# A change to a kernel

A Trainium2 kernel in Tile. Each change is traced through the code before it is run; then its result is given, and at the end why.

## The inputs

From the reference program:

~~~python
D_MODEL = 1024
BATCH = 1
SEQ = 128
DEPTH = 2
DEC_BATCH = 1
DEC_SEQ = 512
PAST_LEN = 128
GRID_W = 64
N_AH_LAYERS = (DEPTH + 1) // 2
N_ML_LAYERS = DEPTH // 2
A_HEADS = 4
A_KV_HEADS = 2
A_GROUP = A_HEADS // A_KV_HEADS
A_HEAD_DIM = 128
A_Q = A_HEADS * A_HEAD_DIM
A_KV = A_KV_HEADS * A_HEAD_DIM
Q_BLOCK = 128
ROPE_THETA = 10000.0
HY_CH = D_MODEL // 2
HY_BANDS = 8
HY_EMB = 1 + 2 * HY_BANDS
HY_W = 64
HY_TARGET = 1e-2
HY_FAST_PCT = 0.3
HY_SLOW_PCT = 1.5
HY_MAX_DECAY = math.log(HY_TARGET) / HY_FAST_PCT
HY_MIN_DECAY = math.log(HY_TARGET) / HY_SLOW_PCT
AH_IN = A_Q + 2 * A_KV + 3 * HY_CH
AH_OUT = A_Q + HY_CH
ML_HEADS = 8
ML_HEAD_DIM = D_MODEL // ML_HEADS
ML_W = ML_HEADS * ML_HEAD_DIM
ML_IN = 4 * ML_W + 4 * ML_HEADS
ML_CHUNK = 64
D_FF = 2816
NORM_EPS = 1e-6
NEG_BIG = -1e30
kernel_name = 'hybrid_diffusion_step'
~~~

The reference program's inputs, by name, type and shape:

~~~text
x_prompt: float32 [1, 128, 1024]
x_sample: float32 [1, 512, 1024]
cache_attn_k: float32 [1, 1, 128, 2, 128]
cache_attn_v: float32 [1, 1, 128, 2, 128]
state_mlstm_C: float32 [1, 1, 2, 8, 128, 128]
state_mlstm_n: float32 [1, 1, 2, 8, 128]
state_mlstm_m: float32 [1, 1, 2, 8]
c: float32 [1, 1024]
c_ctx: float32 [1024]
w_mod: float32 [2, 1024, 6144]
b_mod: float32 [2, 6144]
norm_mix_pre: float32 [2, 1024]
norm_mix_post: float32 [2, 1024]
norm_ffn_pre: float32 [2, 1024]
norm_ffn_post: float32 [2, 1024]
ffn_w_up: float32 [2, 1024, 5632]
ffn_conv_w: float32 [2, 3, 5632]
ffn_conv_b: float32 [2, 5632]
ffn_w_down: float32 [2, 2816, 1024]
ah_w_in: float32 [1, 1024, 2560]
ah_w_out: float32 [1, 1024, 1024]
attn_q_norm: float32 [1, 128]
attn_k_norm: float32 [1, 128]
hy_conv_w: float32 [1, 3, 1536]
hy_conv_b: float32 [1, 1536]
hy_w1: float32 [1, 17, 64]
hy_b1: float32 [1, 64]
hy_w2: float32 [1, 64, 64]
hy_b2: float32 [1, 64]
hy_w3: float32 [1, 64, 1024]
hy_b3: float32 [1, 1024]
hy_sin_freq: float32 [1, 2, 64]
hy_skip: float32 [1, 512]
ml_w_in: float32 [1, 1024, 4128]
ml_b_gates: float32 [1, 32]
ml_conv_w: float32 [1, 3, 2048]
ml_conv_b: float32 [1, 2048]
ml_head_norm: float32 [1, 1024]
ml_w_out: float32 [1, 1024, 1024]
~~~

## The kernel

This version passes the check below. Parts that the changes do not touch are left out, as marked.

~~~python
import math
from contextlib import ExitStack
import numpy as np
import concourse.bass as bass
import concourse.tile as tile
from concourse import mybir
from concourse._compat import with_exitstack
F32 = mybir.dt.float32
FR = mybir.dt.float32r
I32 = mybir.dt.int32
BF = mybir.dt.bfloat16
AF = mybir.ActivationFunctionType
ALU = mybir.AluOpType
AX = mybir.AxisListType
P = 128
D = 1024
KT = D // P
LS, LP = 512, 128
T = LS + LP
# ... lines 20 to 28 left out
HC = 512
HE = 17
HW = 64
# ... lines 32 to 49 left out
class Order:
# ... lines 51 to 64 left out
        self.slots = {k: [0.0] * n for k, n in self.cap.items()}
# ... lines 66 to 68 left out
        self.after = None
# ... lines 70 to 125 left out
    def side_after(self, *aps):
        self.after = self.avail(aps)
    def side_free(self, ap):
        self.after = self.last[ap.name][0]
    def spawn(self, gen, after=(), low=0.0, lead=None, urgent=False):
# ... lines 131 to 139 left out
        return t if all(k in self.ready for k in r) else None
# ... lines 141 to 176 left out
        assert w is not None, [(x[1].__name__, x[2]) for x in self.sides]
# ... lines 178 to 201 left out
    def gave(self, kind, ap):
        self.slots[kind].append(self.last[ap.name][0])
class Lane:
    def __init__(self, od, engine, key):
        self.od, self.engine, self.key = od, engine, key
    def cost(self, op, outs, ins, accum):
# ... lines 208 to 211 left out
        one = lambda a: a.free_size() == 1 and n > 1
# ... lines 213 to 253 left out
    def __init__(self, run, src=None, prep=None, hold=False, keys=(), away=False):
        self.run, self.src, self.prep, self.hold, self.keys = run, src, prep, hold, keys
# ... lines 256 to 262 left out
def hybrid_step(ctx: ExitStack, tc: tile.TileContext, A: dict, O: dict):
    od = Order()
# ... lines 265 to 270 left out
    rp = ctx.enter_context(tc.tile_pool(name="rp", bufs=11))
# ... lines 272 to 275 left out
    def const(shape, name, src=None, dt=F32):
# ... lines 277 to 280 left out
    def page(name, dt=F32):
        return pp.tile([P, 648], dt, tag="pg", name=name)
    def row(name, dt=F32):
        return rp.tile([P, D], dt, tag="row", name=name)
    def small(name, n, dt=F32):
        return sp.tile([P, 8], dt, tag="sm", name=name)[:, :n]
    def mm(name):
        t = mmp.tile([P, 1024], F32, tag="mm", name=name)
        od.got("mm", t)
        return t
    def aux(name):
        t = auxp.tile([P, 512], F32, tag="aux", name=name)
        od.got("aux", t)
        return t
    def MM(out, lhsT, rhs, start=True, stop=True):
        r = nc.tensor.matmul(out, lhsT, rhs, start=start, stop=stop)
        n = 1
        for d in rhs.shape[1:]:
            n *= d
        k = lhsT.shape[0] / P
        if rhs.dtype == FR:
            od.issue("PE", max(57.0, 0.4453 * n + 4.0), [out], [lhsT, rhs], 162.0, n / 2.4 * k)
        else:
            od.issue("PE", 2 * max(112.0, n / 1.2 + 4.0), [out], [lhsT, rhs], 165.0, n / 0.6 * k)
# ... lines 305 to 315 left out
    def V(name, i=0, n=1, p0=0, p1=P):
        o = VEC[name][0]
        return vec[p0:p1, o + i : o + i + n]
    def split(h, l, src, eng=None, copy=nc.scalar.copy):
        copy(h, src)
        (eng or nc.vector).tensor_tensor(l, src, h.bitcast(F32), op=ALU.subtract)
# ... lines 322 to 348 left out
    def fm_task(src, act, name, evac, needs=()):
# ... lines 350 to 358 left out
    def fm_head(specs, act, needs_a, needs_b):
# ... lines 360 to 372 left out
        def late(n):
            def run(w):
                m, o = n - n % 2, n % 2 * 512
                own = OWN and n == n_ - 1 and not o
                if own:
                    pl = st[m][:, 512:1024]
                else:
                    od.take("aux")
                    pl = aux(specs[n][1] + "l")
# ... lines 382 to 430 left out
    def tm_tasks(lhs, src, nk, groups, name, finish, prep=None, needs=lambda k, g: (), single=False, tail=False, own=None, stay=(), whole=False):
        out, held, away = [], {}, set()
        def cols(w, c):
# ... lines 434 to 436 left out
        def group(g, order):
            tiles, pss = groups[g], {}
# ... lines 439 to 510 left out
        for ps, c0, c1 in parts:
            nc.scalar.activation(z[:, c0:c1], ps, AF.Identity, bias=V(bname, m), scale=w(1))
        for ps, c0, c1 in parts:
# ... lines 514 to 525 left out
    def mod_shift(l, s, pt, bias):
# ... lines 527 to 530 left out
        src = m if bias else pt3
# ... lines 532 to 544 left out
        while len(early["tiles"]) < min(n, len(early["blocks"])):
            q = len(early["tiles"])
# ... lines 547 to 549 left out
            early["tiles"].append(t)
    def mod_early(l, s, whole):
# ... lines 552 to 565 left out
        def make(n, k):
            src = A["w_mod"][l, k * 256 : (k + 1) * 256, s * D + n * 512 : s * D + n * 512 + 512]
            src = src.rearrange("(j p) c -> p j c", p=P)
# ... lines 569 to 571 left out
            def run(w):
# ... lines 573 to 576 left out
                parts, c = ([early["tiles"][q]], sc) if whole else (w, scr)
# ... lines 578 to 593 left out
    def mod_section(l, s):
        def finish():
            yield
            if s not in (2, 5) and (l, s) in NOFOLD:
                yield "aux"
                pt = aux(f"modt{l}{s}")
                for k in range(KT):
                    for g in range(2):
                        MM(pt[:, 2 * k + g : 2 * k + g + 1], acc[g][:, k * P : (k + 1) * P], ones[:, 0:1])
                mod_shift(l, s, pt, True)
                return
            if s not in (2, 5):
                t, a, b = mw.tile([P, D], F32, tag="mw", name=f"modf{l}{s}"), slice(0, 64), slice(64, P)
# ... lines 607 to 611 left out
                od.side_after(t)
# ... lines 613 to 616 left out
                for k in range(KT):
                    MM(pt[:, 2 * k : 2 * k + 2], t[:, k * P : (k + 1) * P], V("half", 0, 2))
                mod_shift(l, s, pt, True)
                return
            for g in range(2):
                t = row(f"gate{l}{s}{g}")
# ... lines 623 to 625 left out
                od.side_after(low)
                for n in range(2):
                    c = slice(n * 512, n * 512 + 512)
                    yield "aux"
                    pb = aux(f"modp{l}{s}{g}{n}")
                    MM(pb, onesr, h[:, c], True, False)
                    MM(pb, onesr, low[:, c], False, True)
                    nc.vector.tensor_tensor(t[:, c], pb, gain[:, c], op=ALU.mult)
                    od.gave("aux", pb)
# ... lines 635 to 641 left out
        acc = [row(f"acc{l}{s}{g}") for g in range(2)]
        prod = None
        if (l, s) in PAGES:
            prod = [(page(f"modp{l}{s}{n}")[:, 0:512], slice(n * 512, n * 512 + 512)) for n in range(2)]
        elif (l, s) not in WHOLE:
            prod = [(row(f"modp{l}{s}"), slice(0, D))]
        if s in (2, 5):
# ... lines 649 to 652 left out
            gain = row(f"modn{l}{s}")
            src = A["post_mix" if s == 2 else "post_ffn"][l : l + 1, :]
            nc.sync.dma_start(gain, src.broadcast_to([P, D]))
        for k in range(KT):
            if k + 1 < KT:
# ... lines 658 to 660 left out
                w.append(load(k + 1))
            od.side_after(w[k])
            yield
            if k == 1 and s in (2, 5):
                for g, eng in enumerate((nc.vector, nc.gpsimd)):
# ... lines 666 to 672 left out
            else:
                nc.vector.scalar_tensor_tensor(acc[0], w[k], c[:, 0:1], acc[0], op0=ALU.mult, op1=ALU.add)
                for t, a in prod or [(w[k], slice(0, D))]:
                    nc.scalar.mul(t, w[k][:, a], c[:, 1:2])
                    nc.gpsimd.tensor_tensor(acc[1][:, a], acc[1][:, a], t, op=ALU.add)
        od.side_after(*acc)
        yield
        yield from finish()
# ... lines 681 to 686 left out
    def mod_chain(sections, keys):
        yield list(keys)
        for l, s in sections:
            yield from mod_section(l, s)
# ... lines 691 to 700 left out
    def pre_norm(xs, tiles, l, s, act, name, key, xn, pages):
        n = len(tiles)
        ss = small(name + "ss", n)
        for j, i in enumerate(tiles):
            od.side_after(xs[i])
# ... lines 706 to 709 left out
        for c in (slice(0, 512), slice(512, D)):
            for j, i in enumerate(tiles):
# ... lines 712 to 716 left out
        sh, gs = mods[l, s], mods[l, s + 1]
        t0 = tiles[0] * P
        runs = [(max(a, t0), min(b, t0 + n * P), g) for a, b, g in ((0, LS, 0), (LS, T, 1))]
        od.side_after(*[xn[i][:, 0:512] for i in tiles])
        yield
        for k in range(KT):
            yield "aux"
            ps = aux(f"{name}t{k}")
            for j, i in enumerate(tiles):
# ... lines 726 to 730 left out
            for a, b, g in runs:
                if a < b and k % 2 == 0:
                    nc.vector.tensor_scalar(y[:, a - t0 : b - t0], ps[:, a - t0 : b - t0], gs[:, k, g : g + 1],
                                            sh[:, k, g : g + 1], op0=ALU.mult, op1=ALU.add)
                elif a < b:
                    nc.scalar.activation(y[:, a - t0 : b - t0], ps[:, a - t0 : b - t0], AF.Identity,
                                         bias=sh[:, k, g : g + 1], scale=gs[:, k, g : g + 1])
            od.gave("aux", ps)
            c = slice(t0, t0 + n * P)
            split(h[:, c], low[:, c], y, nc.gpsimd if k % 2 else nc.vector,
                  nc.vector.tensor_copy if k % 2 else nc.scalar.copy)
# ... lines 742 to 745 left out
    def first_norm(xs, xT, tiles, junk):
        ss = small(f"x{tiles[0]}ss", len(tiles))
        for j, i in enumerate(tiles):
            od.side_after(xs[i])
# ... lines 750 to 753 left out
        for j, i in enumerate(tiles):
            nc.vector.tensor_scalar(xs[i], xs[i], r[:, j : j + 1], None, op0=ALU.mult)
        for i in tiles:
            od.side_after(xs[i])
# ... lines 758 to 761 left out
            for k in range(KT):
                (nc.vector.tensor_copy if i % 2 else nc.scalar.copy)(
                    xT[k][:, i * P : (i + 1) * P], ps[:, k * P : (k + 1) * P])
            od.gave("mm", ps)
            yield 0
            od.ready.add(("xT", i))
    def first_mod(xT, act):
        yield [("xT", i) for i in range(NTT)] + [("mod", 0, 0), ("mod", 0, 1)]
        sh, gs = mods[0, 0], mods[0, 1]
        act = act()
        for k in range(KT):
            y = xT[k]
            nc.vector.tensor_scalar(y[:, 0:LS], y[:, 0:LS], gs[:, k, 0:1], sh[:, k, 0:1], op0=ALU.mult, op1=ALU.add)
            nc.scalar.activation(y[:, LS:T], y[:, LS:T], AF.Identity, bias=sh[:, k, 1:2], scale=gs[:, k, 1:2])
# ... lines 776 to 783 left out
    def boundary(pss, tiles, l, s, xs, nxt, name, key, pages=None):
# ... lines 785 to 791 left out
        for j, i in enumerate(tiles):
            if nxt is not None and i >= ROWS:
                t[i] = mw.tile([P, D], F32, tag="mw", name=f"{name}t{i}")
            else:
                t[i] = row(f"{name}t{i}")
            nc.scalar.activation(junk, pss[i], AF.Square, accum_out=ss[:, j : j + 1])
            nc.vector.tensor_tensor(t[i], pss[i], mods[l, s, 0 if i < 4 else 1], op=ALU.mult)
            od.gave("mm", pss[i])
            yield 0
        od.side_after(ss)
        yield
        r = rsqrt(ss, n, 1.0 / D, name)
        for j, i in enumerate(tiles):
# ... lines 805 to 810 left out
        yield from pre_norm(xs, tiles, l + (s == 5), 3 if s == 2 else 0, nxt, name + "n", key, t, pages)
    def finish_last(pss, tiles, l, xs):
        i, j = tiles
        ss, v = small("lss", 3), small("lv", 2)
        ti, tj = row("lti"), row("ltj")
        junk = page("lj").bitcast(BF)[:, 0:D]
        yield [("mod", l, 5)]
        H = [slice(0, 512), slice(512, 1024)]
        gi, gj = (mods[l, 5, 0 if x < 4 else 1] for x in tiles)
        nc.scalar.activation(junk, pss[i], AF.Square, accum_out=ss[:, 0:1])
        nc.vector.tensor_tensor(ti, pss[i], gi, op=ALU.mult)
        for c in range(2):
            nc.scalar.activation(junk[:, H[c]], pss[j][c], AF.Square, accum_out=ss[:, c + 1 : c + 2])
            if c == 0:
                nc.vector.tensor_tensor(tj[:, H[0]], pss[j][0], gj[:, H[0]], op=ALU.mult)
# ... lines 826 to 828 left out
        for x, c in ((i, 1), (j, 0), (j, 1)):
            t, q = (ti, 0) if x == i else (tj, 1)
            if (x, c) == (j, 1):
                nc.vector.tensor_tensor(tj[:, H[1]], pss[j][1], gj[:, H[1]], op=ALU.mult)
# ... lines 833 to 841 left out
    C1 = 6.28125
    C2 = float(np.float32(np.float32(pi2 - C1) // 2.0**-22 * 2.0**-22))
    C3 = pi2 - C1 - C2
    PIB = float(np.nextafter(np.float32(np.pi), np.float32(0)))
    def sin_arg(ps, fname, bname, name):
        x = page(name + "x")[:HW, :T]
        k = page(name + "k")[:HW, :T]
        nc.vector.tensor_scalar(x, ps, V(bname, 0, 1, 0, HW), V(fname, 0, 1, 0, HW), op0=ALU.add, op1=ALU.mult)
        nc.vector.tensor_scalar(k, x, 1.0 / pi2, MAGIC, op0=ALU.mult, op1=ALU.add)
        nc.vector.tensor_scalar(k, k, MAGIC, None, op0=ALU.subtract)
        for cc in (C1, C2, C3):
            nc.vector.scalar_tensor_tensor(x, k, -cc, x, op0=ALU.mult, op1=ALU.add)
# ... lines 854 to 886 stand in the diff
        nc.gpsimd.memset(hh[1][HW:P, :T], 0.0)
        nc.gpsimd.memset(hh[1][HW : HW + 1, :T], 1.0)
        src, wt = z[:HE], w[:HE, 0:HW]
        for n, (fn, bn) in enumerate((("hf0", "hb1"), ("hf1", "hb2"))):
            yield "mm"
            ps = mm(f"hyp{n}")
            MM(ps[:HW, 0:512], wt, src[:, 0:512])
            MM(ps[:HW, 512:T], wt, src[:, 512:T])
            x = sin_arg(ps[:HW, 0:T], fn, bn, f"hys{n}")
            od.gave("mm", ps)
            od.side_after(x)
            yield
            h = hh[n]
            nc.scalar.activation(h[:HW, :T], x, AF.Sin)
            src, wt = h[:HW], w[:HW, HW : 2 * HW]
            yield
        hy["h"] = h
        od.ready.add("sin")
    hs, hd = [], []
    def filter_block(b):
        yield ["sin"]
        c = slice(0, HC)
        yield "mm"
        ps = mm(f"hyf{b}")
        for n in range(2):
            MM(ps[:, n * 512 : n * 512 + 512], hy["h"][:, block(b)], hy["w3"][:, n * 512 : n * 512 + 512])
        load_win(b + 2)
        fb = page(f"fb{b}")
        s_, d_ = page(f"hs{b}"), page(f"hd{b}")
        nc.scalar.copy(fb[:, c], ps[:, 512:1024])
        nc.vector.tensor_tensor(s_[:, c], ps[:, 0:512], fb[:, c], op=ALU.add)
        nc.vector.tensor_tensor(d_[:, c], ps[:, 0:512], fb[:, c], op=ALU.subtract)
        od.gave("mm", ps)
        nc.vector.tensor_tensor(s_[:, c], s_[:, c], hy["win"][b][:, c], op=ALU.mult)
        nc.gpsimd.tensor_tensor(d_[:, c], d_[:, c], hy["win"][b][:, c], op=ALU.mult)
        hs.append(s_)
        hd.append(d_)
    hy["win"] = {}
    def load_win(b):
# ... lines 926 to 937 stand in the diff
        ps = mm("gpp")
        for q, s_ in enumerate((hs[4], hd[4])):
            MM(ps[:, q * 512 : q * 512 + 512], hy["dfp"][:, q * P : (q + 1) * P], s_[:, 0:HC])
        nc.scalar.copy(hy["gp"], ps)
        od.gave("mm", ps)
        od.ready.add("G")
    def inline(gen):
        def run(_):
            for r in gen:
                if isinstance(r, str):
                    od.take(r)
                elif isinstance(r, list):
# ... lines 950 to 952 left out
    vx, vt, yv, mix = {}, {}, {}, {}
    def gated_value(i, z1, zv):
        vx[i] = page(f"vx{i}")
        nc.vector.tensor_tensor(vx[i][:, 0:T], z1[:, 0:T], zv[:, 0:T], op=ALU.mult)
        if not vt:
            for b in range(5):
                vt[b] = page(f"vt{b}")
        yield
        for bs in ((0, 1, 2, 3), (4,)):
            yield "aux"
            ps = aux(f"vxt{i}")
            for b in bs:
                TR(ps[:, b % 4 * P : b % 4 * P + P], vx[i][:, block(b)])
            for b in bs:
                nc.scalar.copy(vt[b][:, i * P : (i + 1) * P], ps[:, b % 4 * P : b % 4 * P + P])
            od.gave("aux", ps)
        od.ready.add(("vt", i))
    def load_idft():
# ... lines 971 to 988 stand in the diff
        ps = aux(f"iz{i}")
        for q in range(2):
            MM(ps[:, 0:P], yp[:, q * 256 + cl : q * 256 + cl + P], hy["dfp"][:, 256 + q * P : 256 + (q + 1) * P],
               q == 0, q == 1)
        nc.vector.scalar_tensor_tensor(vx[i][:, LS:T], vx[i][:, LS:T], V("hskip", i), ps[:, 0:P],
                                       op0=ALU.mult, op1=ALU.add)
        od.gave("aux", ps)
        od.ready.add(("y", i))
    def long_conv(hf):
        yield ["G", ("vt", 2 * hf), ("vt", 2 * hf + 1)]
        if hf == 0:
            load_idft()
        gp = hy["gp"]
        cols = slice(hf * 256, hf * 256 + 256)
        vp, yp = page(f"vp{hf}")[:, 0:512], page(f"yp{hf}")[:, 0:512]
        h0, h1 = slice(0, 256), slice(256, 512)
        yield "aux"
        ps = aux(f"vpp{hf}")
        for q, o in enumerate((h0, h1)):
            MM(ps[:, o], hy["dfp"][:, q * P : (q + 1) * P], vt[4][:, cols])
        nc.scalar.copy(vp, ps)
        od.gave("aux", ps)
        gr, gi = gp[:, cols], gp[:, 512 + cols.start : 512 + cols.stop]
        nc.vector.tensor_tensor(yp[:, h0], vp[:, h0], gr, op=ALU.mult)
        nc.gpsimd.tensor_tensor(yp[:, h1], vp[:, h0], gi, op=ALU.mult)
        nc.vector.tensor_tensor(vp[:, h0], vp[:, h1], gi, op=ALU.mult)
        nc.gpsimd.tensor_tensor(vp[:, h1], vp[:, h1], gr, op=ALU.mult)
# ... lines 1016 to 1045 stand in the diff
        nc.gpsimd.tensor_tensor(vx[i][:, 0:T], z[:, 0:T], vx[i][:, 0:T], op=ALU.mult)
        mix[4 + i] = vx[i]
        od.ready.add(("mix", 4 + i))
    at = {}
    def attn_setup():
        at["rope"] = page("rope")[:, 0:512].rearrange("p (i a b) -> p i a b", i=4, a=2)
        nc.sync.dma_start(at["rope"], A["rope"])
        at["qkg"] = row("qkg")[:, 0:768].rearrange("p (a b) -> p a b", a=6)
        nc.sync.dma_start(at["qkg"], A["qk_gain"])
        at["T"] = [page(f"qkT{h}") for h in range(NH + 2)]
        at["kc"] = const([P, 2 * P], "kc", A["cache_kT"])
        at["vv"] = [page(f"vv{i}") for i in range(3)]
        at["v"] = [at["vv"][i // 2][:, (i % 2) * 256 : (i % 2) * 256 + 256] for i in range(6)]
        nc.sync.dma_start(at["v"][5], A["cache_v"])
    def qkv_evac(ps, i):
        nc.scalar.copy(at["v"][i], ps[:, 768:1024])
        six = lambda x: x.rearrange("p (a b) -> p a b", a=6)
        yield [("mod", 0, 3 + EARLY)] + [("qk", j) for j in range(i - 1)]
        sq = row(f"qsq{i}")
# ... lines 1065 to 1072 left out
        od.gave("mm", ps)
# ... lines 1074 to 1077 left out
        else:
# ... lines 1079 to 1091 left out
            nc.vector.tensor_tensor(x1, x1, t, op=ALU.subtract)
            nc.vector.tensor_tensor(x2, x2, u, op=ALU.add)
        yield
        tk = slice(i * P, (i + 1) * P)
        for g in range(2):
# ... lines 1097 to 1100 left out
            for a in range(3):
                nc.scalar.copy(at["T"][3 * g + a][:, tk], pt[:, a * P : (a + 1) * P])
            od.gave("aux", pt)
# ... lines 1104 to 1106 left out
    def scores(kv, i, a):
        h, nm = 2 * kv + a, f"{2 * kv + a}{i}"
        tk = slice(i * P, (i + 1) * P)
        nk = 5 if i < 4 else 1
        ps = mm(f"s{nm}")
        q, k = at["T"][h][:, tk], at["T"][NH + kv]
        if i < 4:
            MM(ps[:, 0:512], q, k[:, 0:LS])
            MM(ps[:, 512:640], q, at["kc"][:, kv * P : (kv + 1) * P])
        else:
            MM(ps[:, 0:P], q, k[:, LS:T])
# ... lines 1118 to 1123 left out
        od.gave("mm", ps)
        return p, su, rr
    def attend():
# ... lines 1127 to 1129 left out
        def transposed(u, p):
# ... lines 1131 to 1136 left out
            nc.scalar.copy(pth[u][:, 0 : nk * P], pt[:, 0 : nk * P])
            od.gave("mm", pt)
        def values(u):
            kv, i, a = u
            nk = 5 if i < 4 else 1
            h, tk = 2 * kv + a, slice(i * P, (i + 1) * P)
            po = aux(f"po{kv}{i}{a}")
            for b in range(nk):
                v = at["v"][(b if b < 4 else 5) if i < 4 else 4]
                MM(po[:, 0:P], v[:, kv * P : (kv + 1) * P], pth[u][:, b * P : (b + 1) * P], b == 0, b == nk - 1)
# ... lines 1147 to 1149 left out
            nc.scalar.copy(mix[h][:, tk], po[:, 0:P])
            od.gave("aux", po)
# ... lines 1152 to 1170 left out
        for n, u in enumerate(units):
# ... lines 1172 to 1195 left out
    def up_specs(l, act, hid):
# ... lines 1197 to 1214 left out
        for j in range(NJ):
            specs.append((A["w_up"][l, j], f"g{l}{j}", gate(j)))
            specs.append((A["w_up"][l, NJ + j], f"u{l}{j}", value(j)))
        return specs
    NPRE, PREH = 5, 5
    def ffn(l, act, nxt, xs):
# ... lines 1221 to 1230 left out
        for t in tm_tasks(
# ... lines 1232 to 1236 left out
                prep=prep, tail=l == 1):
# ... lines 1238 to 1248 left out
    R = 40
# ... lines 1250 to 1252 left out
    def gates(parts):
        gi, gf = page("gi")[:R, :T], page("gf")[:R, :T]
        for pg, c0, c1 in parts:
            nc.scalar.activation(gi[:, c0:c1], pg[0:R], AF.Identity, bias=V("gb", 0, 1, 0, R))
            nc.scalar.activation(gf[:, c0:c1], pg[64 : 64 + R], AF.Identity, bias=V("gb", 0, 1, 64, 64 + R))
        od.spawn(gate_chain(gi, gf))
    def gate_chain(gi, gf):
# ... lines 1260 to 1265 left out
        mp, dm, ws = small("mp", 5)[:R], small("dm", 5)[:R], small("ws", 5)[:R]
# ... lines 1267 to 1272 left out
        nc.vector.scalar_tensor_tensor(lf, gf, 0.0, t1, op0=ALU.min, op1=ALU.subtract)
        f8, b8 = slice(0, 8), slice(32, 40)
        for rows, d in ((f8, lambda ap: ap), (b8, lambda ap: ap[:, ::-1])):
            nc.vector.tensor_tensor_scan(d(b_[rows]), d(cm[rows]), d(lf[rows]), 0.0, ALU.mult, ALU.add)
            nc.vector.tensor_tensor_scan(d(m_[rows, 0:LS]), d(lf[rows, 0:LS]), d(gi[rows, 0:LS]),
                                         V("m0", 0, 1, rows.start, rows.stop), ALU.add, ALU.max)
            nc.vector.tensor_tensor_scan(d(m_[rows, LS:T]), d(lf[rows, LS:T]), d(gi[rows, LS:T]), 0.0,
# ... lines 1280 to 1282 left out
        nc.sync.dma_start(O["new_m"][8:16, :], m_[32:40, LS : LS + 1])
        nc.vector.tensor_copy(mp[f8, 0:1], V("m0", 0, 1, 0, 8))
        nc.vector.tensor_copy(mp[f8, 1:4], m_[f8, 127:384:128])
        nc.vector.tensor_copy(mp[b8, 3:4], V("m0", 0, 1, 32, 40))
        nc.vector.tensor_copy(mp[b8, 0:3], m_[b8, 128:385:128])
        nc.vector.tensor_tensor(dm[f8], b_[f8, 127:640:128], m_[f8, 127:640:128], op=ALU.subtract)
        nc.vector.tensor_tensor(dm[b8], b_[b8, 0:513:128], m_[b8, 0:513:128], op=ALU.subtract)
        nc.vector.tensor_tensor(ws, dm, mp, op=ALU.add)
        ng, aa = page("negM")[:R, :T], page("aa")[:R, :T]
        nc.vector.tensor_tensor(ng, b_, m_, op=ALU.subtract)
        nc.vector.tensor_tensor(aa, gi, b_, op=ALU.subtract)
# ... lines 1294 to 1328 left out
        ps = aux("wsp")
# ... lines 1330 to 1390 left out
    def direction(h, d, q, v1, kw, ssb, cb, hs, co):
# ... lines 1392 to 1399 left out
        for c in range(5):
            s = slice(c * P, (c + 1) * P)
            nc.vector.scalar_tensor_tensor(w[:, s], mb[:, s], col[:, c, 0, g : g + 1], msk[:, d, :],
                                           op0=ALU.add, op1=ALU.add)
        od.gave("mm", mb)
# ... lines 1405 to 1407 left out
        od.side_after(kw, v1)
        yield "aux"
        pd = aux(f"dl{nm}")
        for n in range(3):
            c = seq[n]
            MM(pd[:, n * 129 : n * 129 + 129], kw[:, c * P : (c + 1) * P], v1[:, c, :])
# ... lines 1414 to 1417 left out
        od.gave("aux", pd)
        od.side_after(cb)
        yield "mm"
        nu = page(f"nu{nm}")[:, 0:645].rearrange("p (c e) -> p c e", c=5)
        ps = mm(f"it{nm}")
        t4 = ps.rearrange("p (c e) -> p c e", c=4)
        for c in range(4):
            MM(t4[:, c, 0:129], q[:, c * P : (c + 1) * P], cb[:, c, :])
        nc.vector.tensor_tensor(nu[:, 0:4, :], t4[:, :, 0:129],
                                bc(col[:, 0:4, 1, g].unsqueeze(2), [P, 4, 129]), op=ALU.mult)
        od.gave("mm", ps)
        od.side_after(w)
        yield "aux"
        pin = aux(f"pi{nm}")
        MM(pin[:, 0:129], w[:, LS:T], v1[:, 4, :])
        nc.scalar.copy(nu[:, 4, :], pin[:, 0:129])
        od.gave("aux", pin)
        yield "mm"
        ps = mm(f"in{nm}")
        i4 = ps.rearrange("p (c e) -> p c e", c=4)
        for c in range(4):
            MM(i4[:, c, 0:129], w[:, c * P : (c + 1) * P], v1[:, c, :])
        nc.vector.tensor_tensor(nu[:, 0:4, :], nu[:, 0:4, :], i4[:, :, 0:129], op=ALU.add)
        od.gave("mm", ps)
# ... lines 1442 to 1446 left out
        if ("hd", h) not in od.ready:
            nc.vector.tensor_tensor(c5(hs[:, 0:T]), nu[:, :, 0:P], bc(dn.unsqueeze(2), [P, 5, P]), op=ALU.mult)
            od.ready.add(("hd", h))
        else:
            for c in range(5):
                s = slice(c * P, (c + 1) * P)
                nc.vector.scalar_tensor_tensor(hs[:, s], nu[:, c, 0:P], dn[:, c : c + 1], hs[:, s],
                                               op0=ALU.mult, op1=ALU.add)
            od.ready.add(("hs", h))
        yield "aux"
        pc = aux(f"pc{nm}")
        MM(pc[:, 0:P], v1[:, 4, 0:P], kw[:, LS:T])
        MM(pc[:, P : P + 1], kw[:, LS:T], v1[:, 4, P : P + 1])
        nc.scalar.copy(co[:, d * P : d * P + P], pc[:, 0:P])
        nc.sync.dma_start(O["new_C"][d, h], co[:, d * P : d * P + P])
        nc.vector.tensor_copy(ml["n"][:, 8 * d + h : 8 * d + h + 1], pc[:, P : P + 1])
        od.gave("aux", pc)
        od.ready.add(("pc", h, d))
    def head_mix(h):
# ... lines 1466 to 1471 left out
        od.side_after(k)
        yield "mm"
        ps = mm(f"kT{h}")
# ... lines 1475 to 1477 left out
        for d in range(2):
# ... lines 1479 to 1481 left out
            kw.append(t)
        od.gave("mm", ps)
        od.side_after(q)
        yield "mm"
        ps = mm(f"ST{h}")
        for c in range(5):
            s = slice(c * P, (c + 1) * P)
            MM(ps[:, s], k[:, s], q[:, s])
        ssb = page(f"ss{h}")
        nc.scalar.activation(ssb[:, 0:T], ps[:, 0:T], AF.Copy, scale=0.25 * kscale)
        od.gave("mm", ps)
        hs, co = page(f"hs{h}"), page(f"co{h}")
        for d in range(2):
            od.spawn(direction(h, d, q, v1, kw[d], ssb, cb[d], hs, co), lead=DLEAD)
        yield [("hs", h)]
        ss = small(f"hss{h}", 5)
        for c in range(5):
            s = slice(c * P, (c + 1) * P)
            nc.scalar.activation(co[:, 2 * P : 3 * P], hs[:, s], AF.Square, accum_out=ss[:, c : c + 1])
        yield
        r = rsqrt(ss, 5, 1.0 / DH, f"hn{h}")
        nc.vector.tensor_tensor(c5(hs[:, 0:T]), c5(hs[:, 0:T]), bc(r.unsqueeze(2), [P, 5, P]), op=ALU.mult)
# ... lines 1504 to 1506 left out
        ps = mm(f"hT{h}")
        for c in range(5):
            TR(ps[:, c * P : (c + 1) * P], hs[:, c * P : (c + 1) * P])
        nc.vector.scalar_tensor_tensor(o[:, 0:T], ps[:, 0:T], V("mnorm", h), o[:, 0:T], op0=ALU.mult, op1=ALU.mult)
        od.gave("mm", ps)
# ... lines 1512 to 1516 left out
    fs = [inline(filter_block(b)) for b in range(5)] + [inline(filter_spectrum(ft)) for ft in range(3)]
# ... lines 1518 to 1530 left out
    def hyena_rest():
        for hf in range(2):
            yield from long_conv(hf)
# ... lines 1534 to 1546 left out
    tasks.append(spawn_mods(SLACK0, *[(0, 3), (0, 4)][: 1 + EARLY], keys=k0 + k1))
# ... lines 1548 to 1562 left out
    def load_x(_):
        od.need([("mod", 0, 3), ("mod", 0, 4)] + [("qk", i) for i in range(NTT)])
        for i in range(NTT):
            xs[i] = row(f"x{i}")
            nc.sync.dma_start(xs[i], A["x"][i * P : (i + 1) * P, :])
        yield
    tasks.append(Task(load_x))
    act1 = Lazy("a1")
    tasks += out_proj(mix, "w_out0", [4, 5, 6, 7, 0, 1, 2, 3], 0, act1, xs, HALVES, "o0")
    act2 = Lazy("a2")
    tasks.append(spawn_mods(SLACK2, (1, 0), (1, 1), (0, 5), (1, 3), (1, 4), keys=[("hid", 0, J0)]))
# ... lines 1574 to 1578 left out
    tasks.append(Task(consts1))
# ... lines 1580 to 1588 left out
    ts += [fm_task(src, act2, n, f) for src, n, f in hsp[PREH:]]
    ts += [fm_task(src, act2, n, f, [("hs", h - 2)] if 1 < h < NMH else ()) for h, (src, n, f) in hu]
# ... lines 1591 to 1593 left out
    tasks += out_proj(mix1, "w_out1", list(range(8)), 1, act3, xs, HALVES, "o1")
# ... lines 1595 to 1598 left out
    tasks.append(Task(fin_n))
    tasks.append(spawn_mods(SLACK4, (1, 5), keys=[("hid", 1, J1)]))
    tasks += ffn(1, act3, None, xs)
    wt_tasks = [t for t in tasks if t.src is not None]
# ... lines 1603 to 1605 left out
    def issue(n):
        while state["dma"] < min(n, len(wt_tasks)):
            t = wt_tasks[state["dma"]]
            t.raw = rw.tile([P, 1024], F32, tag="raw", name=f"wr{state['dma']}")
            three = len(t.src.shape) == 3
            if state["dma"] >= 3:
                od.dma = max(od.dma, od.last[wt_tasks[state["dma"] - 3].raw.name][0])
            nc.sync.dma_start(t.raw.rearrange("p (j c) -> p j c", j=2) if three else t.raw, t.src)
# ... lines 1614 to 1639 left out
            done = True
            if ahead > NEXT:
                return done
        return done
    def release(away=False):
        state["live"] -= not away
        issue(state["split"] + state["raws"])
        prefetch()
    state["cur"] = -1
    od.idle = lambda: prefetch(9)
    def load_x0(tiles):
        for i in tiles:
# ... lines 1652 to 1658 stand in the diff
    nc.sync.dma_start(hy["w"][:HW, HW : 2 * HW], A["hy_w2"])
    early_load(2)
    for f in early["bias"]:
        f()
    load_x0(HALVES[0])
    early_load(4)
    load_x0(HALVES[1])
    early_load(6)
    nc.sync.dma_start(hy["w3"], A["hy_w3"])
    load_win(0)
# ... lines 1669 to 1676 stand in the diff
    od.spawn(filters())
    od.spawn(first_norm(xa, xT, range(NTT), junk), [xa[0]])
    od.spawn(first_mod(xT, act0))
    for t in tasks:
        if t.src is not None:
            state["cur"] = wt_tasks.index(t)
        prefetch(0)
        for n, _ in enumerate(t.run(t.w)):
            if n == 0:
                prefetch()
            od.pump()
        if t.src is not None and not t.hold:
            release()
    od.drain()
def _consts():
    f64 = np.float64
    out = {"ident": np.eye(P, dtype=np.float32)}
# ... lines 1694 to 1711 stand in the diff
    out["dft_p"] = np.concatenate([c_.T, s_.T], 1)
    out["idft_p"] = np.concatenate([c_, s_], 1)
    zs, ws = [], []
    mx, mn = math.log(1e-2) / 0.3, math.log(1e-2) / 1.5
    deltas = np.abs(np.linspace(mn, mx, HC, dtype=np.float32)).astype(f64)
    for L in (LS, LP):
        tt = np.linspace(0.0, 1.0, L, dtype=np.float32)
        bands = np.arange(1, 9, dtype=np.float32)
        ang = (np.float32(2.0 * np.pi) * tt[:, None]).astype(np.float32) * bands
        ang = ang.astype(np.float32).astype(f64)
        zs.append(np.concatenate([tt[:, None], np.cos(ang), np.sin(ang)], -1).T)
        ws.append(np.exp(-tt.astype(f64)[:, None] * deltas))
# ... lines 1724 to 1731 stand in the diff
    colp = np.tile(np.arange(64), LS // 64).astype(np.float32)
    inv = (np.float32(10000.0) ** (-np.arange(32, dtype=np.float32) / np.float32(32))).astype(np.float32)
    ang = np.concatenate([row[:, None] * inv, colp[:, None] * inv], -1).astype(np.float32).astype(f64)
    rope = np.stack([np.cos(ang), np.sin(ang)], 1)
    out["rope"] = rope.reshape(4, P, 2, 64).transpose(1, 0, 2, 3)
    cm = np.ones((40, T))
    cm[:8, ::P] = 0.0
    cm[32:, P - 1 :: P] = 0.0
    out["cmask"] = cm
    i = np.arange(P)
    tm = np.zeros((P, 2, P))
    tm[:, 0, :] = np.where(i[:, None] <= i[None, :], 0.0, NEG)
# ... lines 1744 to 1746 left out
def _layout(i):
    f = np.float32
    A = _consts()
    A["x"] = np.concatenate([i["x_sample"][0], i["x_prompt"][0]], 0)
    def tiles(w):
        k, m = w.shape
        return np.ascontiguousarray(w.reshape(k // P, P, m // P, P).transpose(2, 1, 0, 3)).reshape(m // P, P, k)
    def cols(v):
        return v.reshape(-1, P).T
# ... lines 1756 to 1765 left out
    gate = np.zeros((D, P), f)
    gb = np.zeros((P, 1), f)
    for q in range(4):
        gate[:, 32 * q : 32 * q + 8] = ml[:, 4 * D + 8 * q : 4 * D + 8 * q + 8]
        gb[32 * q : 32 * q + 8, 0] = i["ml_b_gates"][0][8 * q : 8 * q + 8]
    A["w_gate"] = tiles(gate)[0]
    A["hy_w1"], A["hy_w2"] = i["hy_w1"][0], i["hy_w2"][0]
    A["hy_w3"] = np.concatenate([i["hy_w3"][0], i["hy_b3"], np.zeros((P - HW - 1, D), f)], 0)
    A["qk_gain"] = np.broadcast_to(
        np.stack([i["attn_q_norm"][0]] * 4 + [i["attn_k_norm"][0]] * 2)[None], (P, 6, P))
    A["cache_kT"] = i["cache_attn_k"][0, 0].transpose(2, 1, 0).reshape(P, 256)
    A["cache_v"] = i["cache_attn_v"][0, 0].reshape(P, 256)
    C0 = np.zeros((2, 8, P, 129), f)
# ... lines 1779 to 1781 left out
    vec = np.zeros((P, NV), f)
    def put(name, a):
        vec[: a.shape[0], VEC[name][0] : VEC[name][1]] = a
    for l in range(2):
        put(f"g_mix{l}", cols(i["norm_mix_pre"][l]))
        put(f"g_ffn{l}", cols(i["norm_ffn_pre"][l]))
        put(f"fw{l}", cols(i["ffn_conv_w"][l].reshape(-1)))
        put(f"fb{l}", cols(i["ffn_conv_b"][l]))
    put("hw", cols(i["hy_conv_w"][0].reshape(-1)))
    put("hb", cols(i["hy_conv_b"][0]))
    put("hskip", cols(i["hy_skip"][0]))
    put("mw", cols(i["ml_conv_w"][0].reshape(-1)))
    put("mb", cols(i["ml_conv_b"][0]))
    put("mnorm", cols(i["ml_head_norm"][0]))
    put("gb", gb)
    m0 = np.zeros((40, 1), f)
    m0[0:8, 0], m0[32:40, 0] = i["state_mlstm_m"][0, 0, 0], i["state_mlstm_m"][0, 0, 1]
    put("m0", m0)
    put("c", np.stack([cols(i["c"][0]), cols(i["c_ctx"])], 2).reshape(P, 16))
# ... lines 1801 to 1804 left out
    ids = np.zeros((P, 40), f)
# ... lines 1806 to 1808 left out
    comb = np.zeros((5, 4), f)
# ... lines 1810 to 1813 left out
    put("half", np.repeat(np.eye(2, dtype=f), P // 2, 0))
    for l in range(2):
        put(f"bm{l}", cols(i["b_mod"][l]))
# ... lines 1817 to 1822 left out
def kernel(**inputs):
    import concourse.bacc as bacc
    from concourse.bass_utils import run_bass_kernel_spmd
    arrays = _layout({k: np.asarray(v) for k, v in inputs.items()})
    nc = bacc.Bacc("TRN2", target_bir_lowering=False, num_devices=1)
    A = {k: nc.dram_tensor(f"in_{k}", a.shape, mybir.dt.from_np(a.dtype), kind="ExternalInput").ap()
# ... lines 1829 to 1834 left out
    return (
        y[LS:].reshape(1, LP, D),
        y[:LS].reshape(1, LS, D),
        r["out_new_k"].reshape(1, 1, LP, 2, DH),
        r["out_new_v"].reshape(1, 1, LP, 2, DH),
        r["out_new_C"].reshape(1, 1, 2, NMH, DH, DH),
        np.ascontiguousarray(r["out_new_n"].T).reshape(1, 1, 2, NMH, DH),
        r["out_new_m"].reshape(1, 1, 2, NMH),
    )
~~~

## The check

Each version is built for the chip and then run in the instruction-level simulator with its race detector on. The run must end, and the outputs must be finite and agree with the reference within bounds. A version can fail by a data race, a semaphore race, a deadlock, NaN or inf, wrong values, a read of memory that it has not written, or a refusal by the build. The simulator fills memory that was never written with NaN and refuses most reads of bytes that still belong to an earlier tile. Tile gives a tile its slot at its first write; tiles of one tag take their slots in the order in which the code first writes them, while other ready work may be reordered; a deadlock over slots is found when the kernel is built.

## Change 1, to the kernel above

~~~diff
--- before.py
+++ after.py
@@ -854,33 +854,39 @@
         nc.vector.tensor_scalar(x, x, PIB, -PIB, op0=ALU.min, op1=ALU.max)
         return x
     def block(b):
-        if b == 4:
-            return slice(LS, T)
-        t0 = (b // 2) + 2 * P * (b % 2)
-        return slice(t0, t0 + 2 * P - 1, 2)
+        return slice(LS, T) if b == 4 else slice(b, LS, 4)
     hy = {}
-    def forward(ft, src_c, src_s, cols, C, S, name):
-        n = cols.stop - cols.start
-        for comp, src, dst in ((0, src_c, C), (1, src_s, S)):
-            one = n <= 256
-            yield "aux" if one else "mm"
-            ps = (aux if one else mm)(f"{name}f{comp}")
-            w = 256 if one else 512
-            for par in range(2):
-                for q in range(2):
-                    o = (par * 2 + comp) * 256 + ft * P
-                    MM(ps[:, par * w : par * w + n], hy["dft"][q][:, o : o + P],
-                       src[par * 2 + q][:, cols], q == 0, q == 1)
-            yield
-            t = page(f"{name}o{comp}")[:, 0:n]
-            nc.scalar.copy(t, ps[:, w : w + n])
-            nc.vector.tensor_tensor(dst[:, 0:n], ps[:, 0:n], t, op=ALU.add)
-            if comp == 0:
-                nc.vector.tensor_tensor(dst[:, n : 2 * n], ps[:, 0:n], t, op=ALU.subtract)
-            else:
-                nc.vector.scalar_tensor_tensor(dst[:, n : 2 * n], ps[:, 0:n], -1.0, t, op0=ALU.mult, op1=ALU.add)
-            od.gave("aux" if one else "mm", ps)
-            yield
+    def forward(src_c, src_s, cols, out, name):
+        dft = hy["dft"]
+        w = 256
+        sums, tail = row(f"{name}a"), row(f"{name}t")
+        pss = []
+        for n in range(2):
+            yield "mm"
+            ps = mm(f"{name}f{n}")
+            for q in range(4):
+                b, comp = 2 * (1 - n) + q % 2, q // 2
+                o = (b * 2 + comp) * P
+                MM(ps[:, q * w : q * w + w], dft[:, o : o + P], (src_s if comp else src_c)[b][:, cols])
+            pss.append(ps)
+            if n == 0:
+                nc.scalar.copy(tail, ps)
+                od.gave("mm", ps)
+        yield
+        ps = pss[1]
+        nc.vector.tensor_tensor(sums, ps, tail, op=ALU.add)
+        nc.vector.tensor_tensor(tail, ps, tail, op=ALU.subtract)
+        od.gave("mm", ps)
+        q4 = lambda x: x.rearrange("p (a b) -> p a b", a=4)
+        s4, d4 = q4(sums), q4(tail)
+        o0, o1 = q4(out[0]), q4(out[1])
+        nc.vector.tensor_tensor(o0[:, 0::2], s4[:, 0::2], s4[:, 1::2], op=ALU.add)
+        nc.vector.tensor_tensor(o0[:, 1], s4[:, 0], s4[:, 1], op=ALU.subtract)
+        nc.vector.tensor_tensor(o0[:, 3], s4[:, 3], s4[:, 2], op=ALU.subtract)
+        nc.vector.tensor_tensor(o1[:, 0], d4[:, 0], d4[:, 3], op=ALU.add)
+        nc.vector.tensor_tensor(o1[:, 3], d4[:, 1], d4[:, 2], op=ALU.add)
+        nc.vector.tensor_tensor(o1[:, 1:3], d4[:, 0:2], d4[:, 3:1:-1], op=ALU.subtract)
+        yield
     def filters():
         z, w = hy["z"], hy["w"]
         hh = [page(f"hyh{n}") for n in range(2)]
@@ -926,12 +932,11 @@
         if b < 5:
             hy["win"][b] = page(f"win{b}")
             nc.sync.dma_start(hy["win"][b][:, 0:HC], A["hy_win"][b])
-    G = []
-    def filter_spectrum(ft):
-        if ft < 2:
-            gc, gs = row(f"gc{ft}"), row(f"gs{ft}")
-            yield from forward(ft, hs, hd, slice(0, HC), gc, gs, f"g{ft}")
-            G.append((gc, gs))
+    G = {}
+    def filter_spectrum(n):
+        if n < 2:
+            G[n] = row(f"ga{n}"), row(f"gb{n}")
+            yield from forward(hs, hd, slice(n * 256, n * 256 + 256), G[n], f"g{n}")
             return
         hy["gp"] = row("gp")
         yield "mm"
@@ -971,18 +976,16 @@
         hy["dfi"] = row("dfi")
         nc.sync.dma_start(hy["dfi"], A["idft_s"])
         nc.sync.dma_start(hy["dfp"][:, 256:512], A["idft_p"])
-    def inverse(i, ab, yp):
+    def inverse(i, uv, yp):
         cl = (i % 2) * P
         ps = aux(f"iy{i}")
-        for par in range(2):
-            for n, (ft, comp) in enumerate(((0, 0), (0, 1), (1, 0), (1, 1))):
-                o = ((2 if par else 2 * ft) + comp) * 256
-                MM(ps[:, par * 256 : par * 256 + 256],
-                   ab[par * 2 + comp][:, ft * 256 + cl : ft * 256 + cl + P],
-                   (hy["dft"][ft] if par else hy["dfi"])[:, o : o + 256], n == 0, n == 3)
-        yield
-        ys = vx[i][:, 0:LS].rearrange("p (t a) -> p t a", a=2)
-        nc.vector.scalar_tensor_tensor(ys, ys, V("hskip", i), ps.rearrange("p (a t) -> p t a", a=2),
+        for b in range(4):
+            for comp in range(2):
+                MM(ps[:, b * P : b * P + P], uv[b][:, comp * 256 + cl : comp * 256 + cl + P],
+                   hy["dfi"][:, (b * 2 + comp) * P : (b * 2 + comp) * P + P], comp == 0, comp == 1)
+        yield
+        ys = vx[i][:, 0:LS].rearrange("p (t a) -> p t a", a=4)
+        nc.vector.scalar_tensor_tensor(ys, ys, V("hskip", i), ps.rearrange("p (a t) -> p t a", a=4),
                                        op0=ALU.mult, op1=ALU.add)
         od.gave("aux", ps)
         yield "aux"
@@ -1016,30 +1019,38 @@
         nc.vector.tensor_tensor(yp[:, h0], yp[:, h0], vp[:, h0], op=ALU.subtract)
         nc.vector.tensor_tensor(yp[:, h1], yp[:, h1], vp[:, h1], op=ALU.add)
         yield
-        ab = [page(f"ab{hf}{q}")[:, 0:512] for q in range(4)]
-        for ft in range(2):
-            C, S = page(f"vc{ft}{hf}")[:, 0:512], page(f"vs{ft}{hf}")[:, 0:512]
-            yield from forward(ft, vt, vt, cols, C, S, f"v{ft}{hf}")
-            two = lambda x: x.rearrange("p (a b) -> p a b", a=2)
-            gc, gs = (two(x)[:, :, cols] for x in G[ft])
-            m1, m2 = page(f"m1{ft}{hf}")[:, 0:512], page(f"m2{ft}{hf}")[:, 0:512]
-            nc.vector.tensor_tensor(two(m1), two(C), gc, op=ALU.mult)
-            nc.gpsimd.tensor_tensor(two(m2), two(S), gs, op=ALU.mult)
-            nc.vector.tensor_tensor(two(C), two(C), gs, op=ALU.mult)
-            nc.gpsimd.tensor_tensor(two(S), two(S), gc, op=ALU.mult)
-            nc.vector.tensor_tensor(m1, m1, m2, op=ALU.subtract)
+        cs = [row(f"vf{hf}{n}") for n in range(2)]
+        yield from forward(vt, vt, cols, cs, f"v{hf}")
+        x, z = ([page(f"v{n}{q}{hf}")[:, 0:512] for q in range(2)] for n in "xz")
+        sd = []
+        for n in range(2):
+            C, S = cs[n][:, 0:512], cs[n][:, 512:1024]
+            gc, gs = G[hf][n][:, 0:512], G[hf][n][:, 512:1024]
+            nc.vector.tensor_tensor(x[0], C, gc, op=ALU.mult)
+            nc.gpsimd.tensor_tensor(x[1], S, gs, op=ALU.mult)
+            nc.vector.tensor_tensor(C, C, gs, op=ALU.mult)
+            nc.gpsimd.tensor_tensor(S, S, gc, op=ALU.mult)
+            nc.vector.tensor_tensor(x[0], x[0], x[1], op=ALU.subtract)
             nc.vector.tensor_tensor(C, C, S, op=ALU.add)
+            pl, mi = page(f"vp{n}{hf}")[:, 0:512], page(f"vm{n}{hf}")[:, 0:512]
             a, b = slice(0, 256), slice(256, 512)
-            o = slice(ft * 256, ft * 256 + 256)
-            nc.vector.tensor_tensor(ab[0][:, o], m1[:, a], m1[:, b], op=ALU.add)
-            nc.vector.tensor_tensor(ab[2][:, o], m1[:, a], m1[:, b], op=ALU.subtract)
-            nc.vector.tensor_tensor(ab[1][:, o], C[:, a], C[:, b], op=ALU.subtract)
-            nc.vector.tensor_tensor(ab[3][:, o], C[:, a], C[:, b], op=ALU.add)
+            nc.vector.tensor_tensor(pl[:, a], x[0][:, a], x[0][:, b], op=ALU.add)
+            nc.vector.tensor_tensor(pl[:, b], C[:, b if n else a], C[:, a if n else b], op=ALU.subtract)
+            nc.vector.tensor_tensor(mi[:, b if n else a], x[0][:, a], x[0][:, b], op=ALU.subtract)
+            nc.vector.tensor_tensor(mi[:, a if n else b], C[:, a], C[:, b], op=ALU.add)
+            sd.append((pl, mi))
             yield
+        (p0, m0), (p1, m1) = sd
+        uv = [x[0], z[0], x[1], z[1]]
+        nc.vector.tensor_tensor(uv[0], p0, p1, op=ALU.add)
+        nc.vector.tensor_tensor(uv[2], p0, p1, op=ALU.subtract)
+        nc.vector.tensor_tensor(uv[1], m0, m1, op=ALU.add)
+        nc.vector.tensor_tensor(uv[3], m0, m1, op=ALU.subtract)
+        od.side_after(*uv)
         yield
         for i in (2 * hf, 2 * hf + 1):
             yield "aux"
-            yield from inverse(i, ab, yp)
+            yield from inverse(i, uv, yp)
             yield
     def hy_out(i, z):
         yield [("y", i)]
@@ -1652,7 +1663,7 @@
             nc.sync.dma_start(xa[i], A["x"][i * P : (i + 1) * P, :])
     xa = [row(f"xa{i}") for i in range(NTT)]
     hy["z"], hy["w"], hy["w3"] = page("hyz"), page("hyw"), row("hyw3")
-    hy["dft"] = [row(f"dft{q}") for q in range(2)]
+    hy["dft"] = row("dft")
     hy["dfp"] = page("dftp")
     nc.sync.dma_start(hy["z"][:HE, :T], A["hy_z"])
     nc.sync.dma_start(hy["w"][:HE, 0:HW], A["hy_w1"])
@@ -1669,8 +1680,7 @@
     early_load(8)
     issue(3)
     load_win(1)
-    for q in range(2):
-        nc.sync.dma_start(hy["dft"][q], A["dft_s"][q])
+    nc.sync.dma_start(hy["dft"], A["dft_s"])
     nc.sync.dma_start(hy["dfp"][:, 0:256], A["dft_p"])
     xT = [page(f"xT{k}") for k in range(KT)]
     junk = page("xj").bitcast(BF)[:, 0:D]
@@ -1694,18 +1704,14 @@
     def parts(n, t, f, sc=1.0):
         a = 2.0 * np.pi * (f[:, None] + 0.5) * t[None, :] / n
         return np.cos(a) * sc, np.sin(a) * sc
-    f = np.arange(256, dtype=f64)
-    p = np.arange(256, dtype=f64)
-    s = np.zeros((2, P, 4, 256))
-    iv = np.zeros((P, 2, 2, 256))
-    for par in range(2):
-        c_, s_ = parts(1024, 2 * p + par, f)
-        for comp, m in enumerate((c_, s_)):
-            for q in range(2):
-                s[q, :, par * 2 + comp, :] = m[:, q * P : (q + 1) * P].T
-                if par == 0:
-                    iv[:, q, comp, :] = m[q * P : (q + 1) * P, :]
-    out["dft_s"] = s.reshape(2, P, 1024)
+    f = np.arange(P, dtype=f64)
+    s = np.zeros((P, 4, 2, P))
+    iv = np.zeros((P, 4, 2, P))
+    for b in range(4):
+        for comp, m in enumerate(parts(1024, 4 * f + b, f)):
+            s[:, b, comp, :] = m.T
+            iv[:, b, comp, :] = m
+    out["dft_s"] = s.reshape(P, 1024)
     out["idft_s"] = iv.reshape(P, 1024)
     t = np.arange(P, dtype=f64)
     c_, s_ = parts(256, t, t)
@@ -1724,8 +1730,7 @@
     out["hy_z"] = np.concatenate(zs, 1)
     win = np.zeros((5, P, HC))
     for b in range(4):
-        t0 = (b // 2) + 2 * P * (b % 2)
-        win[b] = ws[0][t0 : t0 + 2 * P : 2] / 512.0
+        win[b] = ws[0][b::4] / 512.0
     win[4] = ws[1] / 128.0
     out["hy_win"] = win
     row = np.repeat(np.arange(LS // 64), 64).astype(np.float32)
~~~

### Trace

1. The diff, hunk by hunk.
 - `block(b)`: sample order becomes t = 4p+b for b 0..3.
 - `forward`: rewritten. Eight matmuls go into two `mm` tiles, with rows `sums` and `tail` and outputs `out[0]`, `out[1]`.
 - `filter_spectrum`: `G` becomes a dict by channel half, with rows `ga`, `gb`; it calls `forward(hs, hd, ...)`.
 - `inverse`: reads `uv[b]` and `dfi`, one aux bank, interleave of 4.
 - `long_conv`: rows `vf`, pages `x`, `z`, `vp`, `vm`, products and folding.
 - Setup: `dft` becomes one row, with one DMA.
 - `_consts`: `dft_s` [128,1024], `idft_s`, and window rows `ws[0][b::4]`.

2. `block`. For b=0 `slice(0,512,4)` gives 0..508; for b=3, 3..511; each holds 128 elements, none past LS. The users are the `lhsT` in `filter_block`, the `TR` in `gated_value`, and `win[b] = ws[0][b::4]`. All three take the same order, so filter, window and value samples line up.

3. Tables. `parts(1024, 4 * f + b, f)` gives m[f,t] with angle θ = 2π(f+0.5)(4p+b)/1024, f 0..127. `s` holds m.T, so partition is p and `o = (b * 2 + comp) * P` selects cos or sin of b. The last is b=3, comp=1: o=896, ending at 1024. `iv` holds m with the frequency on partitions, at the same offsets. DMA shapes [128,1024] match `row("dft")` and `row("dfi")`. Closed.

4. PSUM in `forward`. Each `mm` tile is 1024 fp32, 4096 bytes or two 2 KiB banks. q=0,1 fill columns 0..511 and q=2,3 fill 512..1023; no matmul crosses a bank. All use the default start and stop, so a later start in a bank clears only bits and nothing accumulates there; the Trainium skill's PSUM page says first_mm clears bits over the bank, not data. n=0 is copied to `tail` and given back before the next `yield "mm"`. `sums` takes one PSUM and one SBUF input, which is legal. `tail` in place reads and writes the same elements. Closed.

5. What lands where. For n=0, b = 2·(1−0)+q%2, so `tail` is [C2, C3, S2, S3]. For n=1, `ps` is [C0, C1, S0, S1]. Thus sums are [C0+C2, C1+C3, S0+S2, S1+S3], and `tail` becomes the four differences d0..d3.

6. Are the four frequencies right for a single signal? With g=f+0.5, the other frequencies are 512−g, 256−g and 256+g.
 - `o0`: [0]=ΣC, [2]=ΣS, [1]=C0−C1+C2−C3, [3]=S1+S3−S0−S2. At 512−g the angle is πb−θ: cos gives (−1)^b cosθ and sin gives −(−1)^b sinθ. These agree.
 - `o1`: at 256−g the angle is πb/2−θ, so cos is C0+S1−C2−S3 = d0+d3, which is `o1[:, 0]`; sin is −S0+C1+S2−C3 = d1−d2, which is `o1[:, 2]` through `d4[:, 3:1:-1]` (indices 3, 2). At 256+g: cos is d0−d3 and sin is d1+d2. These agree.
 So for `forward(vt, vt, ...)` the transform is exact.

7. Does this hold when `src_c` and `src_s` differ? The filter call is `forward(hs, hd, slice(n * 256, n * 256 + 256), G[n], f"g{n}")`. In `filter_block`, `s_` is (first half + `fb`) times the window and `d_` is (first half − `fb`) times it. A two-sided filter needs gc = Σ hs·cos and gs = Σ hd·sin at every frequency. The removed code kept them apart: comp 0 used only `src_c` and comp 1 only `src_s`, and its fold to 512−f swapped only signs.
 The new line is `(src_s if comp else src_c)[b][:, cols]`, so every S is of `hd` and every C of `hs`.
 - `o0` stays right, since it never mixes C with S.
 - `o1[:, 0]` = (C0−C2)[hs] + (S1−S3)[hd]. The needed value is (C0−C2)[hs] + (S1−S3)[hs].
 - `o1[:, 2]` = (C1−C3)[hs] − (S0−S2)[hd]. The needed value has (C1−C3)[hd].
 The error is ±2(S1−S3) or ±2(C1−C3) of the `fb` part. `fb` comes from columns 512..1023 of `hy_w3`, a separate half, so nothing printed makes it zero.

8. Does a later line undo it? `gc, gs = G[hf][n][:, 0:512], G[hf][n][:, 512:1024]` feeds the products directly, and n=1 uses the wrong `gb` rows. The eight sums hold C only of `hs` and S only of `hd`; S1−S3 of `hs` is never computed, so no later combination can recover it. All 256 frequencies of the middle half, in 512 channels, are wrong. Finding: wrong spectrum.

9. How large is it? The window decays by rates of about 3 to 15 over 512 samples, so the filter's energy sits mostly at low frequencies, and the middle band carries roughly its jump at t=0. C1−C3 of a smooth `fb` is also about the size of that jump, so the relative error is of order one in that band. As a rough estimate this is several percent of the convolution output, which then goes through `hskip`, the gate and `w_out0`. That is far above fp32 rounding, and `split` into high and low parts suggests close bounds. The bounds themselves are not printed.

10. Products and fold. x[0] = C·gc − S·gs; C becomes C·gs + S·gc. For n=0, pl = [A+A', B−B'] and mi = [A−A', B+B'], as 512−g requires. For n=1, pl = [A₋+A₊, B₊−B₋] and mi = [B₋+B₊, A₋−A₊], as b=0 and b=1 require; b=2 and 3 are p0−p1 and m0−m1. `uv` overwrites `x` only after both trips, and its inputs are the `vp` and `vm` pages. Closed as right.

11. `inverse`. b=0..3 at columns b·128 of one aux bank; comp 0 starts, comp 1 accumulates, and the next b starts after that group ends, so clearing the bits loses nothing. `(a t)` with a=4 interleaves t=4p+b. The widest lhsT column is 256+128+128=512. The scale 1/512 stays in `win`. Closed.

12. Row slots: `rp` has 11. In `long_conv` hf=0 the rows are `dft`, `dfi`, four of `G`, `gp`, then `tail`, `sums` and two `vf`, the second first written after the last read of `sums`: 10 live at once, against 8 before. Gate rows, accumulators, or `x` rows first written in between could turn this into a cycle. The order of those spawns lies in lines left out, so this remains a possible deadlock, not a shown one.

13. Inline use: `inline` takes "mm" for each string, and `forward` gives back before the second take; `hs[0..3]` exist since five blocks precede in `fs`. No new hazard is seen there.

14. Weighing. The mixing of `hs` and `hd` in `o1` occurs on every schedule and leaves finite wrong numbers. The tight row count is a possible earlier stop at the build, but no printed line closes the cycle. The remaining doubt is whether a middle-band error fits inside the bounds. The forecast is wrong values.

Verdict before the run: it gives wrong values (chance of passing: 13 in 100).

### Result

The version deadlocked.

~~~text
DeadlockException: Deadlock detected!
Tile qkg_1260 (needed by I-1261, InstDMACopy from kernel.py::230) is waiting for a slot of tag 'row' of pool 'rp' (bufs=11); all of that tag's slots are held by acc040_1224, acc041_1225, dfi_1008, dft_108, ga0_458, ga1_491, gb0_459, gb1_492, gp_524, vf00_1176, vf01_1177.
If the tiles on a line above must be live at the same time, raise bufs= for their tag or give some of them another tag.
  line 1836, in kernel: with tile.TileContext(nc) as tc:
~~~

## Trying a fix

Step 12 names this row shortage: the message's `qkg` meets seven spectrum rows, `vf00`, `vf01` and two `acc04` rows, 11 held of 11. The repair moves the `vf` data and value `sums` to pages, reusing finished ones. Step 7's mixed sources are mended with it, as no deadlock cure would.

~~~diff
--- before.py
+++ after.py
@@ -860,5 +860,11 @@
         dft = hy["dft"]
         w = 256
-        sums, tail = row(f"{name}a"), row(f"{name}t")
+        same = src_c is src_s
+        if same:
+            sums = [page(f"{name}a{c}")[:, 0:512] for c in range(2)]
+        else:
+            sr = row(f"{name}a")
+            sums = [sr[:, 0:512], sr[:, 512:1024]]
+        tail = row(f"{name}t")
         pss = []
         for n in range(2):
@@ -875,16 +881,32 @@
         yield
         ps = pss[1]
-        nc.vector.tensor_tensor(sums, ps, tail, op=ALU.add)
+        for c, t in enumerate(sums):
+            hc = slice(c * 512, c * 512 + 512)
+            nc.vector.tensor_tensor(t, ps[:, hc], tail[:, hc], op=ALU.add)
         nc.vector.tensor_tensor(tail, ps, tail, op=ALU.subtract)
         od.gave("mm", ps)
-        q4 = lambda x: x.rearrange("p (a b) -> p a b", a=4)
-        s4, d4 = q4(sums), q4(tail)
-        o0, o1 = q4(out[0]), q4(out[1])
-        nc.vector.tensor_tensor(o0[:, 0::2], s4[:, 0::2], s4[:, 1::2], op=ALU.add)
-        nc.vector.tensor_tensor(o0[:, 1], s4[:, 0], s4[:, 1], op=ALU.subtract)
-        nc.vector.tensor_tensor(o0[:, 3], s4[:, 3], s4[:, 2], op=ALU.subtract)
-        nc.vector.tensor_tensor(o1[:, 0], d4[:, 0], d4[:, 3], op=ALU.add)
-        nc.vector.tensor_tensor(o1[:, 3], d4[:, 1], d4[:, 2], op=ALU.add)
-        nc.vector.tensor_tensor(o1[:, 1:3], d4[:, 0:2], d4[:, 3:1:-1], op=ALU.subtract)
+        two = lambda x: x.rearrange("p (a b) -> p a b", a=2)
+        d4 = tail.rearrange("p (a b) -> p a b", a=4)
+        if not same:
+            yield "mm"
+            ps = mm(f"{name}fx")
+            for q in range(4):
+                b, comp = 1 + 2 * (q // 2), q % 2
+                o = (b * 2 + comp) * P
+                MM(ps[:, q * w : q * w + w], dft[:, o : o + P], (src_c if comp else src_s)[b][:, cols])
+            t = out[1][0]
+            nc.scalar.copy(t, ps[:, 512:1024])
+            nc.vector.tensor_tensor(d4[:, 1::2], two(ps[:, 0:512]), two(t), op=ALU.subtract)
+            od.gave("mm", ps)
+        a2, b2 = two(sums[0]), two(sums[1])
+        (c0, s0), (c1, s1) = [[two(x) for x in pair] for pair in out]
+        nc.vector.tensor_tensor(c0[:, 0], a2[:, 0], a2[:, 1], op=ALU.add)
+        nc.vector.tensor_tensor(c0[:, 1], a2[:, 0], a2[:, 1], op=ALU.subtract)
+        nc.vector.tensor_tensor(s0[:, 0], b2[:, 0], b2[:, 1], op=ALU.add)
+        nc.vector.tensor_tensor(s0[:, 1], b2[:, 1], b2[:, 0], op=ALU.subtract)
+        nc.vector.tensor_tensor(c1[:, 0], d4[:, 0], d4[:, 3], op=ALU.add)
+        nc.vector.tensor_tensor(c1[:, 1], d4[:, 0], d4[:, 3], op=ALU.subtract)
+        nc.vector.tensor_tensor(s1[:, 0], d4[:, 1], d4[:, 2], op=ALU.subtract)
+        nc.vector.tensor_tensor(s1[:, 1], d4[:, 1], d4[:, 2], op=ALU.add)
         yield
     def filters():
@@ -937,5 +959,6 @@
         if n < 2:
             G[n] = row(f"ga{n}"), row(f"gb{n}")
-            yield from forward(hs, hd, slice(n * 256, n * 256 + 256), G[n], f"g{n}")
+            halves = [(t[:, 0:512], t[:, 512:1024]) for t in G[n]]
+            yield from forward(hs, hd, slice(n * 256, n * 256 + 256), halves, f"g{n}")
             return
         hy["gp"] = row("gp")
@@ -1020,10 +1043,11 @@
         nc.vector.tensor_tensor(yp[:, h1], yp[:, h1], vp[:, h1], op=ALU.add)
         yield
-        cs = [row(f"vf{hf}{n}") for n in range(2)]
+        cs = [[page(f"vf{hf}{n}{q}")[:, 0:512] for q in range(2)] for n in range(2)]
         yield from forward(vt, vt, cols, cs, f"v{hf}")
-        x, z = ([page(f"v{n}{q}{hf}")[:, 0:512] for q in range(2)] for n in "xz")
+        z = [page(f"vz{q}{hf}")[:, 0:512] for q in range(2)]
         sd = []
         for n in range(2):
-            C, S = cs[n][:, 0:512], cs[n][:, 512:1024]
+            C, S = cs[n]
+            x = [page(f"vx{n}{q}{hf}")[:, 0:512] for q in range(2)]
             gc, gs = G[hf][n][:, 0:512], G[hf][n][:, 512:1024]
             nc.vector.tensor_tensor(x[0], C, gc, op=ALU.mult)
@@ -1033,5 +1057,5 @@
             nc.vector.tensor_tensor(x[0], x[0], x[1], op=ALU.subtract)
             nc.vector.tensor_tensor(C, C, S, op=ALU.add)
-            pl, mi = page(f"vp{n}{hf}")[:, 0:512], page(f"vm{n}{hf}")[:, 0:512]
+            pl, mi = x[1], S
             a, b = slice(0, 256), slice(256, 512)
             nc.vector.tensor_tensor(pl[:, a], x[0][:, a], x[0][:, b], op=ALU.add)
@@ -1042,5 +1066,5 @@
             yield
         (p0, m0), (p1, m1) = sd
-        uv = [x[0], z[0], x[1], z[1]]
+        uv = [z[0], z[1], p0, m0]
         nc.vector.tensor_tensor(uv[0], p0, p1, op=ALU.add)
         nc.vector.tensor_tensor(uv[2], p0, p1, op=ALU.subtract)
~~~

At `qkg`, seven spectrum rows and two `acc04` rows leave room; with `tail` and `qkg` the count is 11. Value work peaks at seven pages including `yp`, against nine before, though pages are held at other times and the pool's size is left out. The extra filter matmuls give `hd` to C1, C3 and `hs` to S1, S3, so the hidden value error should go too. A page cycle, or another row user near hf 1, is the main risk. Chance of passing: 68 in 100.

The patched version passed the check.

The run confirms that the build ends and every check passes; the patched version was not run on a chip. Moving the `vf` data and the value `sums` to pages cures the slot fault for the check. It takes more pages while `forward` runs and adds four matmuls per filter half. The page moves, the reuse of `x[1]` and `S`, and the mending of `hs` and `hd` were not tested apart, so none is proven needed alone. The forecast's page risk rested on a left-out pool size.

## Why change 1 failed

Tag `row` of pool `rp` has `bufs=11`, so a twelfth row that is live with the others waits, and the build refuses a wait that nothing can end. Before the change the same moment held eight table and spectrum rows, two accumulators and the gain row: 11, which fits. The message does not print which edge keeps the holders from being released; likely their remaining readers stand behind work that needs the waiting row.

On a chip. The build stops while the instructions are being ordered, so no program exists and nothing reaches a chip.

The trace in hindsight. Step 12 stopped short. It counted the rows inside `forward` but left the result as a possible deadlock, and step 14 then ranked it below wrong values. Step 12 did name accumulators among the rows that could be taken in between, but it did not add them to its count and did not name `qkg`. The forecast in step 14 and the verdict therefore named the wrong failure.

Both other takers are printed: `acc = [row(f"acc{l}{s}{g}") for g in range(2)]` and `at["qkg"] = row("qkg")[:, 0:768]`. Even after `sums` and `tail` are released, 7 + 2 + 2 + 1 = 12. Step 13, "No new hazard is seen there", looked at PSUM order and `hs`, not at row slots.

The mixing of `hs` and `hd` in steps 7 and 8 holds by the algebra, but no run showed it as a failure, since the build stopped first. The patched version computes the odd blocks of the filter from the other source as well, so it passed without the mixing; whether the bounds would have caught it stays untested.

To carry over. When a change makes more tiles of a tag live at once, add them up together with those of tasks that can run in between, such as `acc` and `qkg`, and compare the sum with `bufs`. A build deadlock on slots comes before any wrong value.
